# A change to a kernel

A Trainium2 kernel in Tile. Each change is traced through the code before it is run; then its result is given, and at the end why.

## The inputs

From the reference program:

~~~python
D_MODEL = 2048
BATCH = 1
SEQ = 512
DEPTH = 1
D_MIX = D_MODEL
GLA_HEADS = 4
GLA_DK = 64
GLA_DV = 128
GLA_GATE_RANK = 16
GLA_GATE_NORMALIZER = 16.0
HGRN_HEADS = 4
HGRN_DK = 128
HGRN_DV = 128
MLA_HEADS = 8
MLA_Q_RANK = 512
MLA_KV_RANK = 512
MLA_NOPE = 128
MLA_ROPE = 64
MLA_DV = 128
ROPE_THETA = 10000.0
D_FF = -(-8 * D_MODEL // (3 * 256)) * 256
CHUNK = 64
Q_BLOCK = 128
EPS = 1e-6
IN_SIZES = (
    GLA_HEADS * GLA_DK,
    GLA_HEADS * GLA_DK,
    GLA_HEADS * GLA_DV,
    GLA_GATE_RANK,
    GLA_HEADS * GLA_DV,
    HGRN_HEADS * HGRN_DK,
    HGRN_HEADS * HGRN_DK,
    HGRN_HEADS * HGRN_DV,
    HGRN_HEADS * HGRN_DV,
    MLA_Q_RANK,
    MLA_KV_RANK,
    MLA_ROPE,
)
D_IN = sum(IN_SIZES)
kernel_name = "hybrid_gla_hgrn2_mla_sandwich_trunk"
_first_inputs = setup_inputs
_narrow_inputs = setup_inputs
~~~

The reference program's inputs, by name, type and shape:

~~~text
x: float32 [1, 512, 2048]
positions: int32 [1, 512]
attn_pre_norm: float32 [1, 2048]
w_in: float32 [1, 2048, 4688]
gla_gate_w2: float32 [1, 16, 256]
gla_gate_b: float32 [1, 256]
gla_out_norm: float32 [1, 128]
hgrn_lb_logits: float32 [1, 512]
hgrn_out_norm: float32 [1, 128]
mla_q_norm: float32 [1, 512]
mla_wq_b: float32 [1, 512, 1536]
mla_kv_norm: float32 [1, 512]
mla_wkv_b: float32 [1, 512, 2048]
mla_out_norm: float32 [1, 1024]
w_out: float32 [1, 2048, 2048]
attn_post_norm: float32 [1, 2048]
ffn_pre_norm: float32 [1, 2048]
w_gate: float32 [1, 2048, 5632]
w_up: float32 [1, 2048, 5632]
w_down: float32 [1, 5632, 2048]
ffn_post_norm: float32 [1, 2048]
~~~

## The kernel

This version passes the check below. Parts that the changes do not touch are left out, as marked.

~~~python
from contextlib import ExitStack, contextmanager
import numpy as np
import concourse.bass as bass
import concourse.tile as tile
from concourse import mybir
F32 = mybir.dt.float32
F32R = mybir.dt.float32r
I32 = mybir.dt.int32
U8 = mybir.dt.uint8
AF = mybir.ActivationFunctionType
ALU = mybir.AluOpType
PSUM = bass.MemoryType.PSUM
P = 128
S = 512
D = 2048
KT = D // P
DFF = 5632
FT = DFF // P
EPS = 1e-6
NTT = S // P
NU = 62
NMIX = 17
NEXT = 24
NEA = 8
NPRE = 24
NUNIT = FT
NLAST = 6
NWARM = 0
LEVELS = (64, 32, 16, 8, 4, 2, 1)
O_GQ, O_GK, O_GV, O_GLOW, O_GOUT = 0, 256, 512, 1024, 1040
O_HQ, O_HF, O_HI, O_HOUT = 1552, 2064, 2576, 3088
O_QC, O_KVC, O_KPE = 3600, 4112, 4624
C_PRE, C_POST, C_FFN = 0, 16, 32
C_MQ, C_MKV, C_MO = 48, 52, 56
C_GO, C_HO, C_LB, C_GB = 64, 65, 66, 70
C_INVF, C_SGN = 72, 73
NCC = 74
TWO_PI = 2.0 * np.pi
M23 = float(1.5 * 2 ** 23)
M34 = float(1.5 * 2 ** 34)
def _bits12(v):
    m, e = np.frexp(v)
    return float(np.ldexp(np.floor(m * 4096.0), e - 12))
# ... lines 44 to 46 left out
class Net:
    def __init__(self, tc, t, out):
        self.tc = tc
        self.nc = tc.nc
        self.t = t
        self.out = out
        self.uid = 0
    def nm(self, s):
        self.uid += 1
        return f"{s}{self.uid}"
    def u(self, dt=F32):
        return self.U.tile([P, 512], dt, tag="u", name=self.nm("u"))
    def mx(self, dt=F32):
        return self.M.tile([P, 512], dt, tag="m", name=self.nm("m"))
    def sm(self, n=4, dt=F32):
        return self.C.tile([P, 8], dt, tag="small", name=self.nm("sm"), bufs=24)[:, :n]
    def acc(self):
        return self.PA.tile([P, 512], F32, tag="acc", name=self.nm("acc"))
    def aux(self):
        return self.PX.tile([P, 512], F32, tag="aux", name=self.nm("aux"))
    def hp(self, off=40000):
        return self.tc.high_priority(off)
    def wsplit(self, src, n=1024, pool=0):
        nc = self.nc
        with self.hp():
            st = self.R.tile([P, 1024], F32, tag="ws", name=self.nm("ws"), bufs=self.nw[0])[:, :n]
            nc.sync.dma_start(st, src)
            h = self.R.tile([P, 1024], F32R, tag="wh", name=self.nm("wh"), bufs=self.nw[1])[:, :n]
            nc.scalar.activation(h, st, AF.Copy)
            lo = self.R.tile([P, 1024], F32R, tag="wl", name=self.nm("wl"), bufs=self.nw[2])[:, :n]
            d = n - pool
            nc.vector.tensor_tensor(lo[:, :d], st[:, :d], h[:, :d], op=ALU.subtract)
            if pool:
                nc.gpsimd.tensor_tensor(lo[:, d:], st[:, d:], h[:, d:], op=ALU.subtract)
        return h, lo
    def mm3(self, ps, ah, al, bh, bl, start, stop):
        mm = self.nc.tensor.matmul
        mm(ps, lhsT=ah, rhs=bh, start=start, stop=False)
        mm(ps, lhsT=ah, rhs=bl, start=False, stop=False)
        mm(ps, lhsT=al, rhs=bh, start=False, stop=stop)
    def split(self, src, hi=None, lo=None, alloc=None):
        alloc = alloc or self.u
        hi = alloc(F32R) if hi is None else hi
        lo = alloc(F32R) if lo is None else lo
        self.nc.scalar.activation(hi, src, AF.Copy)
        self.nc.vector.tensor_tensor(lo, src, hi, op=ALU.subtract)
        return hi, lo
    def gemm_fm(self, w, blk, xs, evac, ps=None):
        nk = len(xs)
        ps = ps or [self.acc(), self.acc()]
        for kc in range(nk // 4):
            wh, wl = self.wsplit(w[blk, kc])
            for k4 in range(4):
                k = kc * 4 + k4
                xh, xl = xs[k]
                for c in range(2):
                    sl = slice(k4 * 256 + c * P, k4 * 256 + (c + 1) * P)
                    self.mm3(ps[c], wh[:, sl], wl[:, sl], xh, xl, k == 0, k == nk - 1)
        with self.hp():
            for c in range(2):
                evac(c, ps[c])
    def gemm_tm(self, w, blk, xs, evac):
        nk = len(xs)
        ps = [self.acc() for _ in range(NTT)]
        for kc in range(nk // 2):
# ... lines 112 to 120 left out
        with self.hp():
            for tt in range(NTT):
                evac(tt, ps[tt])
    def rstd(self, ss, n, cols, eng=None):
        nc = self.nc
        eng = eng or nc.vector
# ... lines 127 to 144 left out
    def colsum(self, sqs, ps=None):
        ps = self.aux()[:, :NTT] if ps is None else ps
        for tt in range(NTT):
            for i, sq in enumerate(sqs):
                self.nc.tensor.matmul(ps[:, tt:tt + 1], lhsT=sq[:, tt * P:(tt + 1) * P],
                                      rhs=self.one, start=i == 0, stop=i == len(sqs) - 1)
        return ps
    def bcast(self, r):
        ps = self.aux()
        for tt in range(NTT):
            self.nc.tensor.matmul(ps[:, tt * P:(tt + 1) * P],
                                  lhsT=r[:, tt:tt + 1].broadcast_to([P, P]),
                                  rhs=self.ident, start=True, stop=True)
        return ps
    def colrms(self, sqs, n):
        return self.rstd(self.colsum(sqs), n, NTT)
    def run(self, ctx):
        tc, nc, t = self.tc, self.nc, self.t
        E = ctx.enter_context
        self.C = E(tc.tile_pool(name="cst", bufs=1))
        self.U = E(tc.tile_pool(name="uni", bufs=NU))
        self.PA = E(tc.tile_pool(name="pacc", bufs=4, space=PSUM))
        self.PX = E(tc.tile_pool(name="paux", bufs=4, space=PSUM))
        nc.scalar.preload_act_table_set("natural_log_exp_and_others")
        self.consts()
        with self.ring(3, 2, 2), tc.tile_pool(name="mix", bufs=NMIX) as self.M:
            c = lambda shape, dt, name: self.M.tile(shape, dt, name=name, bufs=1)
            self.rmask = c([P, 512], F32, "rmask")
            self.causal = c([P, 640], F32, "causal")
            self.w2 = c([P, 256], F32, "w2")
            self.rbx = c([P, 512], F32, "rbx")
            self.kph = c([P, 512], F32R, "kph")
            self.kpl = c([P, 512], F32R, "kpl")
            self.mixer()
        with self.ring(3, 3, 3), tc.tile_pool(name="ec", bufs=1, reuse_waits="tile") as self.EC:
            self.wout()
        with self.ring(3, 2, 2), tc.tile_pool(name="ext", bufs=NEXT, reuse_waits="tile") as self.M:
            self.down()
    @contextmanager
    def ring(self, *n):
        self.nw = n
        with self.tc.tile_pool(name=self.nm("ring"), bufs=1, reuse_waits="tile") as self.R:
            yield
    def consts(self):
        nc, t = self.nc, self.t
        c = lambda shape, dt, name: self.C.tile(shape, dt, name=name)
        self.col = c([P, NCC], F32, "col")
        nc.scalar.dma_start(self.col, t["cols"])
        self.ident = c([P, P], F32, "ident")
        nc.scalar.dma_start(self.ident, t["ident"])
        self.one = c([P, 1], F32, "one")
        nc.gpsimd.memset(self.one, 1.0)
        self.lmask = c([P, 7 * 64], U8, "lmask")
    def g(self, i):
        return self.col[:, i:i + 1]
    def load_xk(self, k):
        nc, t = self.nc, self.t
        with self.hp():
            st = self.mx()
            nc.sync.dma_start(st, t["xT"][k])
            xh, xl = self.u(F32R), self.u(F32R)
            nc.scalar.activation(xh, st, AF.Copy, scale=self.g(C_PRE + k))
            nc.vector.scalar_tensor_tensor(xl, st, self.g(C_PRE + k), xh,
                                           op0=ALU.mult, op1=ALU.subtract)
            self.x.append((xh, xl))
        if k == 0:
            self.xss = st
# ... lines 212 to 215 left out
    def first_blocks(self, w, evac):
# ... lines 217 to 223 left out
        ps = [[self.acc(), self.acc()] for _ in range(2)]
        for kc in range(KT // 4):
# ... lines 226 to 241 left out
        self.rx = self.C.tile([P, NTT], F32, name="rx")
# ... lines 243 to 254 left out
    def mixer(self):
        nc, t = self.nc, self.t
        wf, wt = t["wf"], t["wt"]
        def scaled(dst, fn=None, mul=None):
            def ev(c, ps):
                o = self.u()
                dst.append(o)
                if mul is None:
                    nc.vector.tensor_tensor(o, ps, self.rbx, op=ALU.mult)
                else:
                    nc.vector.scalar_tensor_tensor(o, ps, mul, self.rbx,
                                                   op0=ALU.mult, op1=ALU.mult)
                if fn is not None:
                    nc.scalar.activation(o, o, fn)
            return ev
        def tokmaj(dst, fn=AF.Copy):
            def ev(tt, ps):
                o = self.u()
                dst.append(o)
                nc.scalar.activation(o, ps, fn, scale=self.rx[:, tt:tt + 1])
            return ev
        hf, hq, hi, gk, gq, gv, qc, kvc = ([] for _ in range(8))
# ... lines 277 to 283 left out
        def hgrn(h):
            k, b = self.hgrn_prep(h, hf[h])
            yield
            yield from self.gla_group(hq[h], k, b, 1.0, [(hi, h, 0, P, 4 + h)], done)
        def gla(p):
            b = self.gla_prep(p, kpe)
            yield
            yield from self.gla_group(gq[p], gk[p], b, 1.0 / 16.0,
                                      [(gv, 2 * p, 0, 64, 2 * p),
                                       (gv, 2 * p + 1, 64, 128, 2 * p + 1)], done)
        def weave(*gens):
            gens = list(gens)
            while gens:
                for g in list(gens):
                    if next(g, 0) == 0:
                        gens.remove(g)
# ... lines 300 to 326 left out
        def finish():
            for idx, o, r in done:
                sg = gates[2 + idx // 4]
                hs = slice(idx % 4 * P, (idx % 4 + 1) * P)
                for c in range(NTT):
                    cs = slice(c * P, (c + 1) * P)
                    nc.vector.scalar_tensor_tensor(o[:, cs], o[:, cs], r[:, c:c + 1],
                                                   sg[c][:, hs], op0=ALU.mult, op1=ALU.mult)
                y[idx] = o
# ... lines 336 to 339 left out
        for kc in range(2, 4):
            for b in range(2):
                self.wout_chunk(y, b, kc, self.wps2[b])
    def prep_lb(self):
        nc = self.nc
        lg = self.col[:, C_LB:C_LB + 4]
        c = lambda n: self.C.tile([P, 4], F32, name=n)
# ... lines 347 to 357 left out
        nc.vector.tensor_scalar(self.lbn, self.lba, -1.0, None, op0=ALU.mult)
    def softlog(self, src, bias=0.0):
        nc = self.nc
        l = self.mx()
        nc.scalar.activation(l, src, AF.Abs, bias=bias)
        nc.scalar.activation(l, l, AF.Exp, scale=-1.0)
        nc.scalar.activation(l, l, AF.Ln, bias=1.0)
        return l
    def scan(self, lg):
        b = self.mx()
        self.nc.vector.tensor_tensor_scan(b, self.rmask, lg, 0.0, op0=ALU.mult, op1=ALU.add)
        return b
    def hgrn_prep(self, h, x):
        nc = self.nc
        l = self.softlog(x)
        nc.vector.scalar_tensor_tensor(x, x, 0.0, l, op0=ALU.min, op1=ALU.subtract)
        nc.vector.tensor_scalar(x, x, self.lbc[:, h:h + 1], None, op0=ALU.add)
        l2 = self.softlog(x, self.lbn[:, h:h + 1])
        nc.vector.scalar_tensor_tensor(l, x, self.lba[:, h:h + 1], l2, op0=ALU.max, op1=ALU.add)
        b = self.scan(l)
        nc.scalar.activation(x, l, AF.Exp)
        nc.vector.tensor_scalar(x, x, -1.0, 1.0, op0=ALU.mult, op1=ALU.add)
        return x, b
    def low80(self):
        nc, t = self.nc, self.t
        ps = self.acc()
        for kc in range(2):
# ... lines 385 to 393 left out
    def gla_prep(self, p, low):
        nc = self.nc
        ps = self.aux()
        nc.tensor.matmul(ps, lhsT=self.w2[64:80, p * P:(p + 1) * P], rhs=low[64:80, :],
                         start=True, stop=True)
        z = self.mx()
        nc.scalar.activation(z, ps, AF.Identity, bias=self.g(C_GB + p))
        l = self.softlog(z)
        nc.vector.scalar_tensor_tensor(z, z, 0.0, l, op0=ALU.min, op1=ALU.subtract)
        return self.scan(z)
    def gla_group(self, q, k, b, esc, heads, done):
# ... lines 405 to 407 left out
        A = []
        for (_, _, p0, p1, _) in heads:
# ... lines 410 to 421 left out
        for li, s in enumerate(LEVELS):
# ... lines 423 to 457 left out
            else:
                qt = self.M.tile([P, 256], F32, tag="qt", name=self.nm("qt"), bufs=4)
# ... lines 460 to 487 left out
        ps = self.aux()
# ... lines 489 to 492 left out
        ps = self.aux()
# ... lines 494 to 497 left out
        st = self.mx()
# ... lines 499 to 505 left out
        ss = self.sm(NTT * nh)
        for hi, (v, vh, p0, p1, idx) in enumerate(heads):
# ... lines 508 to 526 left out
    def rope_tables(self):
# ... lines 528 to 530 left out
        V = nc.vector
# ... lines 532 to 547 left out
        V.tensor_scalar(self.cosT, r, -2.0, 1.0, op0=ALU.mult, op1=ALU.add)
    def rope(self, x, p1, y):
        nc = self.nc
        xs = self.mx()
        for b in range(0, p1, 64):
            nc.scalar.copy(xs[b:b + 32], x[b + 32:b + 64])
            nc.scalar.copy(xs[b + 32:b + 64], x[b:b + 32])
        nc.gpsimd.tensor_tensor(xs[:p1], xs[:p1], self.sinT[:p1], op=ALU.mult)
        nc.vector.tensor_tensor(y[:p1], x[:p1], self.cosT[:p1], op=ALU.mult)
        nc.vector.tensor_tensor(y[:p1], y[:p1], xs[:p1], op=ALU.add)
    def rope_k(self, low):
        nc = self.nc
        y = self.mx()
        self.rope(low, 64, y)
        nc.scalar.copy(y[64:128], y[0:64])
        self.split(y, self.kph, self.kpl)
# ... lines 564 to 573 left out
        ps = self.bcast(self.colrms(sqs[:1], 512))
        for i, x in enumerate(xs):
            nc.vector.scalar_tensor_tensor(x, x, self.g(c0 + i), ps, op0=ALU.mult, op1=ALU.mult)
    def mla(self, qn, kvn, y):
# ... lines 578 to 586 left out
                def ev_v(tt, ps):
                    o = self.u()
                    nc.scalar.copy(o, ps)
                    v.append(o)
# ... lines 591 to 644 left out
        def transp(s, nk):
            pt = self.aux()
            for c in range(0, nk, P):
                nc.tensor.transpose(pt[:, c:c + P], s[:, c:c + P], self.ident)
            pT = self.mx()
            nc.scalar.copy(pT[:, :nk], pt[:, :nk])
            return pT
# ... lines 652 to 678 left out
        NUN = 8 * NTT
# ... lines 680 to 693 left out
    def wout_chunk(self, y, b, kc, ps, ts=slice(0, S)):
        wh, wl = self.wsplit(self.t["wo"][b, kc])
        for k4 in range(4):
            k = kc * 4 + k4
            yh, yl = y[k]
            for c in range(2):
                sl = slice(k4 * 256 + c * P, k4 * 256 + (c + 1) * P)
                self.mm3(ps[c][:, ts], wh[:, sl], wl[:, sl], yh[:, ts], yl[:, ts],
                         k % 8 == 0, k % 8 == 7)
# ... lines 703 to 719 left out
    def wout(self):
        tc, nc = self.tc, self.nc
        p2 = self.wps2
        self.ms = []
        with ExitStack() as ea:
            self.M = ea.enter_context(tc.tile_pool(name="ea", bufs=NEA, reuse_waits="tile"))
            with self.hp():
                for b in range(2):
                    for c in range(2):
                        m, q = self.u(), self.mx()
                        nc.scalar.copy(m, self.wps[b][c])
                        nc.vector.tensor_copy(q, p2[b][c])
                        self.ms.append(m)
                        p2[b][c] = q
            with tc.manual_schedule(engines={mybir.EngineType.PE, mybir.EngineType.DVE,
                                             mybir.EngineType.Activation, mybir.EngineType.Pool}):
                self.bridge(p2, ea)
    def ev(self):
        return self.EC.tile([P, 256], F32, tag="ev", name=self.nm("ev"), bufs=5)
    def gv(self):
        return self.EC.tile([P, 512], F32, tag="g", name=self.nm("g"), bufs=4)
    def bridge(self, q01, ea):
        tc, nc, t, y = self.tc, self.nc, self.t, self.y
        H = (slice(0, 256), slice(256, 512))
        tt_ = nc.vector.tensor_tensor
        x2d, hd, pcd = t["x2d"], t["hd"], t["pcd"]
        ss = self.C.tile([P, 16], F32, name="ss2")
        mss = self.mx()
        ps, rs, sqs = {}, {}, {}
        hq = lambda: self.M.tile([P, 256], F32, tag="hq", name=self.nm("hq"), bufs=12)
        rm = [self.EC.tile([P, 256], F32, name=f"rm{i}") for i in range(2)]
        r2 = [self.EC.tile([P, 256], F32, name=f"r2{i}") for i in range(2)]
        def ocolsum():
            rs["o"] = self.colsum([self.ssum])
        def orstd():
            rs["o"] = self.rstd(rs["o"], 1024, NTT)
        def obcast():
            rs["o"] = self.bcast(rs["o"])
        def ocopy():
            self.rbm = self.u()
            nc.scalar.copy(self.rbm, rs["o"])
        def ofix(k):
            m, q = self.ms[k], q01[k // 2][k % 2]
            nc.gpsimd.tensor_tensor(q, q, self.rbm, op=ALU.mult)
            nc.gpsimd.tensor_tensor(m, m, q, op=ALU.add)
            sq = mss if k == 0 else q
            nc.scalar.activation(sq, m, AF.Square)
            if k:
                nc.gpsimd.tensor_tensor(mss, mss, sq, op=ALU.add)
        def wout_mm(b, kc, hf):
            def f(wh, wl):
                if kc % 2 == 0:
                    al = self.aux if kc else self.acc
                    ps[b, hf, kc // 2] = al()[:, :256], al()[:, :256]
                p = ps[b, hf, kc // 2]
                for k4 in range(4):
                    k = kc * 4 + k4
                    yh, yl = y[k]
                    for c in range(2):
                        sl = slice(k4 * 256 + c * P, k4 * 256 + (c + 1) * P)
                        self.mm3(p[c], wh[:, sl], wl[:, sl], yh[:, H[hf]], yl[:, H[hf]],
                                 k % 8 == 0, k % 8 == 7)
            return f
        def evac(b, hf):
            if hf == 0:
                self.ms += [self.u(), self.u()]
            for c in range(2):
                m = self.ms[2 * b + c][:, H[hf]]
                tt_(m, ps[b, hf, 1][c], self.rbm[:, H[hf]], op=ALU.mult)
                tt_(m, m, ps[b, hf, 0][c], op=ALU.add)
            sqs[b, hf] = []
            for c in range(2):
                sq = hq()
                nc.scalar.activation(sq, self.ms[2 * b + c][:, H[hf]], AF.Square)
                if b < 7:
                    nc.gpsimd.tensor_tensor(mss[:, H[hf]], mss[:, H[hf]], sq, op=ALU.add)
                sqs[b, hf].append(sq)
        def colsum(hf):
            p = self.aux()
            for i in range(2):
                tt = 2 * hf + i
                ws = [mss[:, tt * P:(tt + 1) * P]]
                ws += [q[:, i * P:(i + 1) * P] for q in sqs[7, hf]]
                for j, wq in enumerate(ws):
                    nc.tensor.matmul(p[:, i:i + 1], lhsT=wq, rhs=self.one,
                                     start=j == 0, stop=j == len(ws) - 1)
            rs[hf] = p[:, :2]
        def rstd(hf):
            rs[hf] = self.rstd(rs[hf], D, 2)
        def bcast(hf):
            p = self.aux()
            for i in range(2):
                nc.tensor.matmul(p[:, i * P:(i + 1) * P],
                                 lhsT=rs[hf][:, i:i + 1].broadcast_to([P, P]),
                                 rhs=self.ident, start=True, stop=True)
            rs[hf] = p[:, :256]
        def rcopy(dst, hf):
            nc.scalar.copy(dst[hf], rs[hf])
        xr = {}
        def xload(hf, k):
            xr[k] = hq()
            nc.sync.dma_start(xr[k], t["xT"][k][:, H[hf]])
        def xk(hf, k):
            m, x = self.ms[k][:, H[hf]], xr.pop(k)
            nc.vector.scalar_tensor_tensor(m, m, self.g(C_POST + k), rm[hf],
                                           op0=ALU.mult, op1=ALU.mult)
            nc.gpsimd.tensor_tensor(m, x, m, op=ALU.add)
        trp = {}
        def tr(kq, tt):
            p = trp[kq, tt] = self.aux()
            for k4 in range(4):
                nc.tensor.transpose(p[:, k4 * P:(k4 + 1) * P],
                                    self.ms[kq * 4 + k4][:, tt * P:(tt + 1) * P], self.ident)
        def trout(kq, tt):
            p = trp.pop((kq, tt))
            o, q = self.mx(), self.mx()
            nc.vector.tensor_copy(o, p)
            nc.sync.dma_start(x2d[tt, kq], o)
            nc.scalar.activation(q, p, AF.Square, accum_out=ss[:, 4 * tt + kq:4 * tt + kq + 1])
        def rstd2(hf):
            r = self.sm(2)
            nc.vector.reduce_sum(r, ss[:, 8 * hf:8 * hf + 8].rearrange("p (t k) -> p t k", t=2),
                                 axis=mybir.AxisListType.X)
            rs[hf] = self.rstd(r, D, 2)
        A = {n: [None] * 8 for n in ("A11", "A12", "A22", "S1", "S2", "S3", "S4")}
        def asplit(n, k, x):
            a = A[n][k] = self.u(F32R)
            nc.scalar.activation(a[:, :256], x, AF.Copy)
            tt_(a[:, 256:], x, a[:, :256], op=ALU.subtract)
        def uk(hf, k):
            m = self.ms[k][:, H[hf]]
            nc.vector.scalar_tensor_tensor(m, m, self.g(C_FFN + k), r2[hf],
                                           op0=ALU.mult, op1=ALU.mult)
            if hf == 0:
                asplit(("A11", "A12")[k // 8], k % 8, m)
        sv = {}
        def spair(k, part):
            a11, a21 = (self.ms[k][:, h] for h in H)
            a12, a22 = (self.ms[k + 8][:, h] for h in H)
            if part == 0:
                s1, s2, s3 = hq(), hq(), hq()
                tt_(s3, a11, a21, op=ALU.subtract)
                tt_(s1, a21, a22, op=ALU.add)
                asplit("S3", k, s3)
                tt_(s2, s1, a11, op=ALU.subtract)
                asplit("S1", k, s1)
                sv[k] = s2
            else:
                s4, s2 = hq(), sv.pop(k)
                tt_(s4, a12, s2, op=ALU.subtract)
                asplit("S2", k, s2)
                asplit("S4", k, s4)
                asplit("A22", k, a22)
        un = [{} for _ in range(NUNIT)]
        cnt = [0]
        wgu = t["wgu"]
        def raw(pool, tag, u, q):
            st = pool.tile([P, 1024], F32, tag=tag, name=self.nm(tag), bufs=3)
            nc.sync.dma_start(st, wgu[u, q])
            return st
        def sp(x, pool=0):
            h = self.R.tile([P, 1024], F32R, tag="wh", name=self.nm("wh"), bufs=self.nw[1])
            nc.scalar.activation(h, x, AF.Copy)
            lo = self.R.tile([P, 1024], F32R, tag="wl", name=self.nm("wl"), bufs=self.nw[2])
            d = 1024 - pool
            tt_(lo[:, :d], x[:, :d], h[:, :d], op=ALU.subtract)
            if pool:
                nc.gpsimd.tensor_tensor(lo[:, d:], x[:, d:], h[:, d:], op=ALU.subtract)
            return h, lo
        def tmp():
            return self.EB.tile([P, 1024], F32, tag="wt", name=self.nm("wt"), bufs=4)
        def tdiff(u, o, a, b):
            d = un[u]
            d[o] = tmp()
            tt_(d[o], d[a], d[b], op=ALU.subtract)
        def early(u, n):
            d = un[u]
            if n == 1:
                d["11"] = raw(self.R, "ws", u, 0)
            elif n == 2:
                d["21"] = raw(self.R, "ws", u, 1)
            elif n == 6:
                tdiff(u, "t2", "22", "t1")
            elif n == 7:
                tdiff(u, "t3", "22", "12")
            elif n == 3:
                tdiff(u, "t4", "t2", "21")
        def start(u):
            d = un[u]
            if u < NPRE:
                d["11"] = raw(self.R, "ws", u, 0)
            d["12"] = raw(self.EB, "wsx", u, 2)
            d["22"] = raw(self.EB, "wsx", u, 3)
            if u < NPRE:
                d["21"] = raw(self.R, "ws", u, 1)
                d["p1"], d["g"] = self.ev(), self.gv()
                nc.sync.dma_start(d["p1"], pcd[u, 0])
                nc.sync.dma_start(d["g"][:, :256], pcd[u, 1])
            tdiff(u, "t1", "12", "11")
        SRC = {1: "11", 2: "21", 6: "t2", 7: "t3", 5: "t1", 3: "22", 4: "t4"}
        KIND = {1: "A11", 2: "A12", 3: "S4", 4: "A22", 5: "S1", 6: "S2", 7: "S3"}
        def prod(u, n, pre):
            def f(wh, wl):
                cnt[0] += 1
                p = (self.acc if pre or cnt[0] % 2 else self.aux)()[:, :256]
                for k in range(8):
                    a, c = A[KIND[n]][k], slice(k * P, (k + 1) * P)
                    self.mm3(p, wh[:, c], wl[:, c], a[:, :256], a[:, 256:], k == 0, k == 7)
                un[u][n] = p
            return f
        def pevac(u, n, pre):
            d = un[u]
            p = d.pop(n)
            if n == 1:
                d["p1"] = self.ev()
                nc.scalar.copy(d["p1"], p)
                if pre:
                    nc.sync.dma_start(pcd[u, 0], d["p1"])
            elif n == 2:
                if pre:
                    c = self.ev()
                    tt_(c, p, d["p1"], op=ALU.add)
                    nc.sync.dma_start(pcd[u, 1], c)
                else:
                    d["g"] = self.gv()
                    tt_(d["g"][:, :256], p, d["p1"], op=ALU.add)
            elif n == 6:
                d["u2"] = self.ev()
                tt_(d["u2"], p, d["p1"], op=ALU.add)
            elif n == 7:
                d["u3"] = self.ev()
                tt_(d["u3"], p, d["u2"], op=ALU.add)
            elif n == 5:
                d["v"], d["u4"] = self.gv(), self.ev()
                tt_(d["u4"], p, d["u2"], op=ALU.add)
                tt_(d["v"][:, 256:], p, d["u3"], op=ALU.add)
            elif n == 3:
                tt_(d["v"][:, :256], p, d["u4"], op=ALU.add)
            else:
                tt_(d["g"][:, 256:], d["u3"], p, op=ALU.subtract)
                nc.scalar.activation(d["g"], d["g"], AF.Silu)
        def hout(u):
            d = un[u]
            tt_(d["v"], d["v"], d["g"], op=ALU.mult)
            nc.sync.dma_start(hd[u], d["v"])
            un[u] = None
        items = [(lambda b=b, kc=kc: self.wsplit(t["wo"][b, kc], 1024, 256), wout_mm(b, kc, hf))
                 for hf in range(2) for b in range(2, 8) for kc in range(4)]
        NB = 24
        pre_, post = {}, {}
        def at(d, i, f, *args):
            d.setdefault(i, []).append((f, args))
        at(post, 0, ocolsum)
        at(pre_, 2, orstd)
        at(post, 3, obcast)
        at(pre_, 5, ocopy)
        for k in range(4):
            at(pre_, 5 + 2 * k, ofix, k)
        for hf in range(2):
            o = hf * NB
            for b in range(2, 8):
                at(pre_, o + 4 * (b - 2) + 5, evac, b, hf)
            z = o + NB
            at(post, z + 1, colsum, hf)
            at(pre_, z + 3, rstd, hf)
            at(post, z + 4, bcast, hf)
            at(pre_, z + 6, rcopy, rm, hf)
            for k in range(KT):
                at(pre_, z + 4 + k // 2, xload, hf, k)
                at(pre_, z + 6 + k // 2, xk, hf, k)
            for kq in range(4):
                for tt in range(2):
                    at(post, z + 8 + 2 * kq, tr, kq, 2 * hf + tt)
                    at(pre_, z + 9 + 2 * kq + tt, trout, kq, 2 * hf + tt)
            at(pre_, z + 17, rstd2, hf)
            at(post, z + 18, bcast, hf)
            at(pre_, z + 20, rcopy, r2, hf)
            if hf == 0:
                for k in range(KT):
                    at(pre_, z + 20 + k // 2, uk, hf, k)
            else:
                for k in range(8):
                    at(pre_, z + 20 + 3 * k, uk, hf, k)
                    at(pre_, z + 20 + 3 * k, uk, hf, k + 8)
                    at(pre_, z + 21 + 3 * k, spair, k, 0)
                    at(pre_, z + 22 + 3 * k, spair, k, 1)
        for u0 in range(0, NPRE, 3):
            for n in (1, 2):
                for u in range(u0, min(u0 + 3, NPRE)):
                    i = len(items)
                    items.append((lambda u=u, n=n: self.wsplit(wgu[u, n - 1], 1024, 256),
                                  prod(u, n, True)))
                    at(pre_, i + 1, pevac, u, n, True)
        npre = len(items)
        tops = {}
        for u in range(NUNIT):
            for n in ((6, 7, 5, 3, 4) if u < NPRE else (1, 2, 6, 7, 5, 3, 4)):
                i = len(items)
                if n == 6:
                    at(tops, i - 1, start, u)
                at(tops, i, early, u, n)
                items.append((lambda u=u, n=n: sp(un[u][SRC[n]]), prod(u, n, False)))
                at(pre_, i + 1, pevac, u, n, False)
            at(pre_, i + 2, hout, u)
        ready = []
        nt = 0
        for i in range(len(items) + 2):
            for f, args in sorted(pre_.get(i, ()), key=lambda v: v[0] is not rcopy):
                f(*args)
            strassen = i + 2 >= npre
            if strassen and not nt:
                nt = npre - 1
                ea.close()
                self.EB = ea.enter_context(tc.tile_pool(name="eb", bufs=1, reuse_waits="tile"))
            while strassen and nt <= i + 3:
                for f, args in tops.get(nt, ()):
                    f(*args)
                nt += 1
            while len(ready) <= min(i + 2, len(items) - 1):
                ready.append(items[len(ready)][0]())
            if i < len(items):
                items[i][1](*ready[i])
                ready[i] = None
            for f, args in post.get(i, ()):
                f(*args)
    def down(self):
        nc, t = self.nc, self.t
        hs = []
        def load(k):
            h = self.u() if k < NU - 34 else self.mx()
            nc.sync.dma_start(h, t["hd"][k])
            hs.append(h)
        for k in range(4):
            load(k)
        gr, x2 = [], {}
        def loads():
            for i in range(4):
                gr.append(self.u())
                nc.scalar.dma_start(gr[i], t["grow"][:, i * 512:(i + 1) * 512].broadcast_to([P, 512]))
            for tt in range(NTT):
                for c in range(4):
                    x2[tt, c] = self.u()
                    nc.scalar.dma_start(x2[tt, c], t["x2d"][tt, c])
        fg, ssc = {}, {}
        def evac(p, tt, ps):
            if p == 0:
                ssc[tt] = self.C.tile([P, 4], F32, name=f"ssc{tt}")
            for c in range(2):
                cc = p * 2 + c
                f = self.u()
                nc.scalar.activation(f, ps[c], AF.Square, accum_out=ssc[tt][:, cc:cc + 1])
                nc.vector.tensor_tensor(f, ps[c], gr[cc], op=ALU.mult)
                fg[tt, cc] = f
        for p in range(2):
            ps = {tt: (self.acc(), self.aux()) for tt in range(NTT)}
            nlast = NLAST if p else 0
            for k in range(FT - nlast):
                wh, wl = self.wsplit(t["wd"][p, k])
                if p == 0 and k + 4 < FT:
                    load(k + 4)
                with self.hp():
                    hh, hl = self.split(hs[k], alloc=self.mx if p or k > 16 else self.u)
                if p == 0 and k == 24:
                    loads()
                for tt in range(NTT):
                    ts = slice(tt * P, (tt + 1) * P)
                    for c in range(2):
                        cs = slice(c * 512, (c + 1) * 512)
                        self.mm3(ps[tt][c], hh[:, ts], hl[:, ts], wh[:, cs], wl[:, cs],
                                 k == 0, k == FT - 1)
            if not p:
                for tt in range(NTT):
                    evac(p, tt, ps[tt])
                continue
            last = []
            for k in range(FT - nlast, FT):
                with self.hp():
                    st = self.R.tile([P, 1024], F32, tag="ws", name=self.nm("ws"), bufs=self.nw[0])
                    nc.sync.dma_start(st, t["wd"][p, k])
                    last.append((self.split(hs[k], alloc=self.mx), [self.split(st[:, :512]),
                                                     self.split(st[:, 512:])]))
            for tt in range(NTT):
                ts = slice(tt * P, (tt + 1) * P)
                for i, ((hh, hl), w) in enumerate(last):
                    for c in range(2):
                        self.mm3(ps[tt][c], hh[:, ts], hl[:, ts], *w[c], False, i == nlast - 1)
                evac(p, tt, ps[tt])
                ss = self.sm(1)
                nc.vector.reduce_sum(ss, ssc[tt], axis=mybir.AxisListType.X)
                r = self.rstd(ss, D, 1)
                for cc in range(4):
                    nc.vector.scalar_tensor_tensor(fg[tt, cc], fg[tt, cc], r, x2[tt, cc],
                                                   op0=ALU.mult, op1=ALU.add)
                    nc.sync.dma_start(self.out[tt * P:(tt + 1) * P, cc * 512:(cc + 1) * 512],
                                      fg[tt, cc])
def _fm(w, cols=None):
    if cols is not None:
        w = w[:, cols]
    k, n = w.shape
    return np.ascontiguousarray(
        w.reshape(k // 512, 4, P, n // 256, 256).transpose(3, 0, 2, 1, 4)
    ).reshape(n // 256, k // 512, P, 1024)
def _tm(w, cols):
    w = w[:, cols]
    k, n = w.shape
    return np.ascontiguousarray(
        w.reshape(k // 256, 2, P, n // 512, 512).transpose(3, 0, 2, 1, 4)
    ).reshape(n // 512, k // 256, P, 1024)
def _r(a, n):
    return np.arange(a, a + n)
def _layout(i):
# ... lines 1131 to 1161 left out
    T = lambda n: f[n][0].reshape(-1, P).T
    invf = np.float32(10000.0) ** (-np.arange(0, 64, 2, dtype=np.float32) / np.float32(64.0))
    sgn = np.where(np.arange(P) % 64 < 32, -1.0, 1.0).astype(np.float32)
    a["cols"] = np.ascontiguousarray(np.concatenate([
        T("attn_pre_norm"), T("attn_post_norm"), T("ffn_pre_norm"), T("mla_q_norm"),
        T("mla_kv_norm"), T("mla_out_norm"), T("gla_out_norm"), T("hgrn_out_norm"),
        T("hgrn_lb_logits"), T("gla_gate_b"), np.tile(invf, 4)[:, None], sgn[:, None]], axis=1))
# ... lines 1169 to 1177 left out
def kernel(**inputs):
# ... lines 1179 to 1182 left out
    t = {n: nc.dram_tensor(n + "_in", v.shape, mybir.dt.from_np(v.dtype),
                           kind="ExternalInput").ap() for n, v in arrays.items()}
    for n, shape in (("x2d", (4, 4, P, 512)), ("hd", (FT, P, 512)), ("pcd", (NPRE, 2, P, 256))):
        t[n] = nc.dram_tensor(n, shape, F32, kind="Internal").ap()
    out = nc.dram_tensor("out_y", (S, D), F32, kind="ExternalOutput").ap()
# ... lines 1188 to 1192 left out
~~~

## The check

Each version is built for the chip and then run in the instruction-level simulator with its race detector on. The run must end, and the outputs must be finite and agree with the reference within bounds. A version can fail by a data race, a semaphore race, a deadlock, NaN or inf, wrong values, a read of memory that it has not written, or a refusal by the build. The simulator fills memory that was never written with NaN and refuses most reads of bytes that still belong to an earlier tile. Tile gives a tile its slot at its first write; tiles of one tag take their slots in the order in which the code first writes them, while other ready work may be reordered; a deadlock over slots is found when the kernel is built. The race detector takes semaphore waits and drains, with what follows from them, as order. Queue order serves between TensorE's matmuls and transposes, except in the row-tile case below; on another engine it does not order a compute instruction's write after an earlier compute instruction's read, whatever the distance. It also counts as data races, when nothing orders them, two engines on one PSUM bank and 32-partition quadrant, reads included; two matmuls from different row tiles of one tiling mode into one bank and quadrant; and two Pool instructions in which different Q7 cores both read or both write the same 16 partitions, the cores being counted from each operand's start partition. A wait on an engine's compute instruction covers its earlier compute instructions. Most reads of SBUF or PSUM bytes last written under another tensor's name are refused, padding included.

## Change 1, to the kernel above

~~~diff
--- before.py
+++ after.py
@@ -1,4 +1,4 @@
-from contextlib import ExitStack, contextmanager
+from contextlib import ExitStack
 import numpy as np
 import concourse.bass as bass
 import concourse.tile as tile
@@ -19,10 +19,12 @@
 EPS = 1e-6
 NTT = S // P
 NU = 62
-NMIX = 17
-NEXT = 24
+NMIX = 15
+NEXT = 22
+NR = 3
+NHU = 30
 NEA = 8
-NPRE = 24
+NPRE = 26
 NUNIT = FT
 NLAST = 6
 NWARM = 0
@@ -59,26 +61,34 @@
     def mx(self, dt=F32):
         return self.M.tile([P, 512], dt, tag="m", name=self.nm("m"))
     def sm(self, n=4, dt=F32):
-        return self.C.tile([P, 8], dt, tag="small", name=self.nm("sm"), bufs=24)[:, :n]
+        return self.C.tile([P, 8], dt, tag="small", name=self.nm("sm"), bufs=20)[:, :n]
     def acc(self):
         return self.PA.tile([P, 512], F32, tag="acc", name=self.nm("acc"))
     def aux(self):
         return self.PX.tile([P, 512], F32, tag="aux", name=self.nm("aux"))
     def hp(self, off=40000):
         return self.tc.high_priority(off)
-    def wsplit(self, src, n=1024, pool=0):
+    def wload(self, src, n=1024):
+        st = self.R.tile([P, 1024], F32, tag="ws", name=self.nm("ws"), bufs=NR)[:, :n]
+        self.nc.sync.dma_start(st, src)
+        return st
+    def whi(self, st, n=1024):
+        h = self.R.tile([P, 1024], F32R, tag="wh", name=self.nm("wh"), bufs=NR)[:, :n]
+        self.nc.scalar.activation(h, st, AF.Copy)
+        return h
+    def wlo(self, st, h, n=1024, pool=0):
         nc = self.nc
+        lo = self.R.tile([P, 1024], F32R, tag="wl", name=self.nm("wl"), bufs=NR)[:, :n]
+        d = n - pool
+        nc.vector.tensor_tensor(lo[:, :d], st[:, :d], h[:, :d], op=ALU.subtract)
+        if pool:
+            nc.gpsimd.tensor_tensor(lo[:, d:], st[:, d:], h[:, d:], op=ALU.subtract)
+        return lo
+    def wsplit(self, src, n=1024):
         with self.hp():
-            st = self.R.tile([P, 1024], F32, tag="ws", name=self.nm("ws"), bufs=self.nw[0])[:, :n]
-            nc.sync.dma_start(st, src)
-            h = self.R.tile([P, 1024], F32R, tag="wh", name=self.nm("wh"), bufs=self.nw[1])[:, :n]
-            nc.scalar.activation(h, st, AF.Copy)
-            lo = self.R.tile([P, 1024], F32R, tag="wl", name=self.nm("wl"), bufs=self.nw[2])[:, :n]
-            d = n - pool
-            nc.vector.tensor_tensor(lo[:, :d], st[:, :d], h[:, :d], op=ALU.subtract)
-            if pool:
-                nc.gpsimd.tensor_tensor(lo[:, d:], st[:, d:], h[:, d:], op=ALU.subtract)
-        return h, lo
+            st = self.wload(src, n)
+            h = self.whi(st, n)
+            return h, self.wlo(st, h, n)
     def mm3(self, ps, ah, al, bh, bl, start, stop):
         mm = self.nc.tensor.matmul
         mm(ps, lhsT=ah, rhs=bh, start=start, stop=False)
@@ -162,12 +172,13 @@
         tc, nc, t = self.tc, self.nc, self.t
         E = ctx.enter_context
         self.C = E(tc.tile_pool(name="cst", bufs=1))
+        self.R = E(tc.tile_pool(name="ring", bufs=1))
         self.U = E(tc.tile_pool(name="uni", bufs=NU))
         self.PA = E(tc.tile_pool(name="pacc", bufs=4, space=PSUM))
         self.PX = E(tc.tile_pool(name="paux", bufs=4, space=PSUM))
         nc.scalar.preload_act_table_set("natural_log_exp_and_others")
         self.consts()
-        with self.ring(3, 2, 2), tc.tile_pool(name="mix", bufs=NMIX) as self.M:
+        with tc.tile_pool(name="mix", bufs=NMIX) as self.M:
             c = lambda shape, dt, name: self.M.tile(shape, dt, name=name, bufs=1)
             self.rmask = c([P, 512], F32, "rmask")
             self.causal = c([P, 640], F32, "causal")
@@ -176,15 +187,10 @@
             self.kph = c([P, 512], F32R, "kph")
             self.kpl = c([P, 512], F32R, "kpl")
             self.mixer()
-        with self.ring(3, 3, 3), tc.tile_pool(name="ec", bufs=1, reuse_waits="tile") as self.EC:
+        with tc.tile_pool(name="ec", bufs=1, reuse_waits="tile") as self.EC:
             self.wout()
-        with self.ring(3, 2, 2), tc.tile_pool(name="ext", bufs=NEXT, reuse_waits="tile") as self.M:
+        with tc.tile_pool(name="ext", bufs=NEXT, reuse_waits="tile") as self.M:
             self.down()
-    @contextmanager
-    def ring(self, *n):
-        self.nw = n
-        with self.tc.tile_pool(name=self.nm("ring"), bufs=1, reuse_waits="tile") as self.R:
-            yield
     def consts(self):
         nc, t = self.nc, self.t
         c = lambda shape, dt, name: self.C.tile(shape, dt, name=name)
@@ -746,9 +752,12 @@
         ss = self.C.tile([P, 16], F32, name="ss2")
         mss = self.mx()
         ps, rs, sqs = {}, {}, {}
+        pre_, post, cur = {}, {}, [0]
         hq = lambda: self.M.tile([P, 256], F32, tag="hq", name=self.nm("hq"), bufs=12)
         rm = [self.EC.tile([P, 256], F32, name=f"rm{i}") for i in range(2)]
         r2 = [self.EC.tile([P, 256], F32, name=f"r2{i}") for i in range(2)]
+        def at(d, i, f, *args):
+            d.setdefault(i, []).append((f, args))
         def ocolsum():
             rs["o"] = self.colsum([self.ssum])
         def orstd():
@@ -783,10 +792,11 @@
         def evac(b, hf):
             if hf == 0:
                 self.ms += [self.u(), self.u()]
+            m = [self.ms[2 * b + c][:, H[hf]] for c in range(2)]
             for c in range(2):
-                m = self.ms[2 * b + c][:, H[hf]]
-                tt_(m, ps[b, hf, 1][c], self.rbm[:, H[hf]], op=ALU.mult)
-                tt_(m, m, ps[b, hf, 0][c], op=ALU.add)
+                tt_(m[c], ps[b, hf, 1][c], self.rbm[:, H[hf]], op=ALU.mult)
+            for c in range(2):
+                tt_(m[c], m[c], ps[b, hf, 0][c], op=ALU.add)
             sqs[b, hf] = []
             for c in range(2):
                 sq = hq()
@@ -833,9 +843,9 @@
         def trout(kq, tt):
             p = trp.pop((kq, tt))
             o, q = self.mx(), self.mx()
-            nc.vector.tensor_copy(o, p)
+            nc.scalar.copy(o, p)
             nc.sync.dma_start(x2d[tt, kq], o)
-            nc.scalar.activation(q, p, AF.Square, accum_out=ss[:, 4 * tt + kq:4 * tt + kq + 1])
+            nc.scalar.activation(q, o, AF.Square, accum_out=ss[:, 4 * tt + kq:4 * tt + kq + 1])
         def rstd2(hf):
             r = self.sm(2)
             nc.vector.reduce_sum(r, ss[:, 8 * hf:8 * hf + 8].rearrange("p (t k) -> p t k", t=2),
@@ -845,7 +855,7 @@
         def asplit(n, k, x):
             a = A[n][k] = self.u(F32R)
             nc.scalar.activation(a[:, :256], x, AF.Copy)
-            tt_(a[:, 256:], x, a[:, :256], op=ALU.subtract)
+            at(pre_, cur[0] + 1, tt_, a[:, 256:], x, a[:, :256], ALU.subtract)
         def uk(hf, k):
             m = self.ms[k][:, H[hf]]
             nc.vector.scalar_tensor_tensor(m, m, self.g(C_FFN + k), r2[hf],
@@ -873,19 +883,6 @@
         un = [{} for _ in range(NUNIT)]
         cnt = [0]
         wgu = t["wgu"]
-        def raw(pool, tag, u, q):
-            st = pool.tile([P, 1024], F32, tag=tag, name=self.nm(tag), bufs=3)
-            nc.sync.dma_start(st, wgu[u, q])
-            return st
-        def sp(x, pool=0):
-            h = self.R.tile([P, 1024], F32R, tag="wh", name=self.nm("wh"), bufs=self.nw[1])
-            nc.scalar.activation(h, x, AF.Copy)
-            lo = self.R.tile([P, 1024], F32R, tag="wl", name=self.nm("wl"), bufs=self.nw[2])
-            d = 1024 - pool
-            tt_(lo[:, :d], x[:, :d], h[:, :d], op=ALU.subtract)
-            if pool:
-                nc.gpsimd.tensor_tensor(lo[:, d:], x[:, d:], h[:, d:], op=ALU.subtract)
-            return h, lo
         def tmp():
             return self.EB.tile([P, 1024], F32, tag="wt", name=self.nm("wt"), bufs=4)
         def tdiff(u, o, a, b):
@@ -893,29 +890,27 @@
             d[o] = tmp()
             tt_(d[o], d[a], d[b], op=ALU.subtract)
         def early(u, n):
-            d = un[u]
-            if n == 1:
-                d["11"] = raw(self.R, "ws", u, 0)
-            elif n == 2:
-                d["21"] = raw(self.R, "ws", u, 1)
+            if n < 3:
+                un[u][SRC[n]] = self.wload(wgu[u, n - 1])
             elif n == 6:
                 tdiff(u, "t2", "22", "t1")
             elif n == 7:
                 tdiff(u, "t3", "22", "12")
             elif n == 3:
                 tdiff(u, "t4", "t2", "21")
-        def start(u):
+        def raws(u):
             d = un[u]
             if u < NPRE:
-                d["11"] = raw(self.R, "ws", u, 0)
-            d["12"] = raw(self.EB, "wsx", u, 2)
-            d["22"] = raw(self.EB, "wsx", u, 3)
+                d["11"] = self.wload(wgu[u, 0])
+            for q in (2, 3):
+                st = self.EB.tile([P, 1024], F32, tag="wsx", name=self.nm("wsx"), bufs=3)
+                nc.sync.dma_start(st, wgu[u, q])
+                d["12" if q == 2 else "22"] = st
             if u < NPRE:
-                d["21"] = raw(self.R, "ws", u, 1)
+                d["21"] = self.wload(wgu[u, 1])
                 d["p1"], d["g"] = self.ev(), self.gv()
                 nc.sync.dma_start(d["p1"], pcd[u, 0])
                 nc.sync.dma_start(d["g"][:, :256], pcd[u, 1])
-            tdiff(u, "t1", "12", "11")
         SRC = {1: "11", 2: "21", 6: "t2", 7: "t3", 5: "t1", 3: "22", 4: "t4"}
         KIND = {1: "A11", 2: "A12", 3: "S4", 4: "A22", 5: "S1", 6: "S2", 7: "S3"}
         def prod(u, n, pre):
@@ -937,9 +932,8 @@
                     nc.sync.dma_start(pcd[u, 0], d["p1"])
             elif n == 2:
                 if pre:
-                    c = self.ev()
-                    tt_(c, p, d["p1"], op=ALU.add)
-                    nc.sync.dma_start(pcd[u, 1], c)
+                    tt_(d["p1"], p, d["p1"], op=ALU.add)
+                    nc.sync.dma_start(pcd[u, 1], d["p1"])
                 else:
                     d["g"] = self.gv()
                     tt_(d["g"][:, :256], p, d["p1"], op=ALU.add)
@@ -950,11 +944,11 @@
                 d["u3"] = self.ev()
                 tt_(d["u3"], p, d["u2"], op=ALU.add)
             elif n == 5:
-                d["v"], d["u4"] = self.gv(), self.ev()
-                tt_(d["u4"], p, d["u2"], op=ALU.add)
+                d["v"] = self.gv()
+                tt_(d["v"][:, :256], p, d["u2"], op=ALU.add)
                 tt_(d["v"][:, 256:], p, d["u3"], op=ALU.add)
             elif n == 3:
-                tt_(d["v"][:, :256], p, d["u4"], op=ALU.add)
+                tt_(d["v"][:, :256], p, d["v"][:, :256], op=ALU.add)
             else:
                 tt_(d["g"][:, 256:], d["u3"], p, op=ALU.subtract)
                 nc.scalar.activation(d["g"], d["g"], AF.Silu)
@@ -963,12 +957,9 @@
             tt_(d["v"], d["v"], d["g"], op=ALU.mult)
             nc.sync.dma_start(hd[u], d["v"])
             un[u] = None
-        items = [(lambda b=b, kc=kc: self.wsplit(t["wo"][b, kc], 1024, 256), wout_mm(b, kc, hf))
+        items = [(lambda b=b, kc=kc: self.wload(t["wo"][b, kc]), wout_mm(b, kc, hf), 256)
                  for hf in range(2) for b in range(2, 8) for kc in range(4)]
         NB = 24
-        pre_, post = {}, {}
-        def at(d, i, f, *args):
-            d.setdefault(i, []).append((f, args))
         at(post, 0, ocolsum)
         at(pre_, 2, orstd)
         at(post, 3, obcast)
@@ -989,26 +980,25 @@
                 at(pre_, z + 6 + k // 2, xk, hf, k)
             for kq in range(4):
                 for tt in range(2):
-                    at(post, z + 8 + 2 * kq, tr, kq, 2 * hf + tt)
-                    at(pre_, z + 9 + 2 * kq + tt, trout, kq, 2 * hf + tt)
-            at(pre_, z + 17, rstd2, hf)
-            at(post, z + 18, bcast, hf)
-            at(pre_, z + 20, rcopy, r2, hf)
+                    at(post, z + 9 + 2 * kq, tr, kq, 2 * hf + tt)
+                    at(pre_, z + 10 + 2 * kq + tt, trout, kq, 2 * hf + tt)
+            at(pre_, z + 18, rstd2, hf)
+            at(post, z + 19, bcast, hf)
+            at(pre_, z + 21, rcopy, r2, hf)
             if hf == 0:
                 for k in range(KT):
-                    at(pre_, z + 20 + k // 2, uk, hf, k)
+                    at(pre_, z + 21 + k // 2, uk, hf, k)
             else:
                 for k in range(8):
-                    at(pre_, z + 20 + 3 * k, uk, hf, k)
-                    at(pre_, z + 20 + 3 * k, uk, hf, k + 8)
-                    at(pre_, z + 21 + 3 * k, spair, k, 0)
-                    at(pre_, z + 22 + 3 * k, spair, k, 1)
-        for u0 in range(0, NPRE, 3):
+                    at(pre_, z + 21 + 3 * k, uk, hf, k)
+                    at(pre_, z + 21 + 3 * k, uk, hf, k + 8)
+                    at(pre_, z + 22 + 3 * k, spair, k, 0)
+                    at(pre_, z + 23 + 3 * k, spair, k, 1)
+        for u0 in range(0, NPRE, 4):
             for n in (1, 2):
-                for u in range(u0, min(u0 + 3, NPRE)):
+                for u in range(u0, min(u0 + 4, NPRE)):
                     i = len(items)
-                    items.append((lambda u=u, n=n: self.wsplit(wgu[u, n - 1], 1024, 256),
-                                  prod(u, n, True)))
+                    items.append((lambda u=u, n=n: self.wload(wgu[u, n - 1]), prod(u, n, True), 256))
                     at(pre_, i + 1, pevac, u, n, True)
         npre = len(items)
         tops = {}
@@ -1016,37 +1006,44 @@
             for n in ((6, 7, 5, 3, 4) if u < NPRE else (1, 2, 6, 7, 5, 3, 4)):
                 i = len(items)
                 if n == 6:
-                    at(tops, i - 1, start, u)
+                    at(tops, i - 2, raws, u)
+                    at(tops, i - 1, tdiff, u, "t1", "12", "11")
                 at(tops, i, early, u, n)
-                items.append((lambda u=u, n=n: sp(un[u][SRC[n]]), prod(u, n, False)))
+                items.append((lambda u=u, n=n: un[u][SRC[n]], prod(u, n, False), 0))
                 at(pre_, i + 1, pevac, u, n, False)
             at(pre_, i + 2, hout, u)
-        ready = []
+        srcs, his, los = [], [], []
         nt = 0
         for i in range(len(items) + 2):
+            cur[0] = i
+            n = min(i + 3, len(items))
+            while len(srcs) < n:
+                srcs.append(items[len(srcs)][0]())
+            while len(his) < n:
+                his.append(self.whi(srcs[len(his)]))
             for f, args in sorted(pre_.get(i, ()), key=lambda v: v[0] is not rcopy):
                 f(*args)
-            strassen = i + 2 >= npre
-            if strassen and not nt:
-                nt = npre - 1
+            if i + 5 == npre:
+                nt = npre - 2
                 ea.close()
                 self.EB = ea.enter_context(tc.tile_pool(name="eb", bufs=1, reuse_waits="tile"))
-            while strassen and nt <= i + 3:
+            while nt and nt <= i + 3:
                 for f, args in tops.get(nt, ()):
                     f(*args)
                 nt += 1
-            while len(ready) <= min(i + 2, len(items) - 1):
-                ready.append(items[len(ready)][0]())
+            while len(los) < n:
+                j = len(los)
+                los.append(self.wlo(srcs[j], his[j], 1024, items[j][2]))
             if i < len(items):
-                items[i][1](*ready[i])
-                ready[i] = None
+                items[i][1](his[i], los[i])
+                his[i] = los[i] = srcs[i] = None
             for f, args in post.get(i, ()):
                 f(*args)
     def down(self):
         nc, t = self.nc, self.t
         hs = []
         def load(k):
-            h = self.u() if k < NU - 34 else self.mx()
+            h = self.u() if k < NHU else self.mx()
             nc.sync.dma_start(h, t["hd"][k])
             hs.append(h)
         for k in range(4):
@@ -1094,8 +1091,7 @@
             last = []
             for k in range(FT - nlast, FT):
                 with self.hp():
-                    st = self.R.tile([P, 1024], F32, tag="ws", name=self.nm("ws"), bufs=self.nw[0])
-                    nc.sync.dma_start(st, t["wd"][p, k])
+                    st = self.wload(t["wd"][p, k])
                     last.append((self.split(hs[k], alloc=self.mx), [self.split(st[:, :512]),
                                                      self.split(st[:, 512:])]))
             for tt in range(NTT):
~~~

### Trace

1. The diff, in order.
 - Constants: `NMIX` 17 to 15, `NEXT` 24 to 22, new `NR = 3` and `NHU = 30`, `NPRE` 24 to 26. The `small` tag has 20 buffers.
 - `wsplit` becomes `wload`, `whi` and `wlo`, on tags `ws`, `wh`, `wl` with 3 slots each. `self.R` is one pool for the whole kernel and `ring` is gone.
 - `evac` issues two multiplies and then two adds. `trout` copies PSUM on ScalarE and squares the SBUF copy.
 - `asplit` writes the high half at once and puts the low half into `pre_[cur[0] + 1]`.
 - `raw` and `sp` go; `raws` moves one index earlier and `t1` becomes its own entry. `pevac` reuses `p1` and `v` in place of `c` and `u4`.
 - The transposes, `rstd2`, `bcast`, `rcopy`, `uk` and `spair` move one index later. Pre units go in groups of four.
 - The main loop fills `srcs`, `his` and `los` separately, and closes `ea` at `i + 5 == npre`. `down` uses `NHU` and `wload`.

2. Space. The `down` phase takes 62 × 2 KiB for `uni`, 9 × 4 KiB for the ring and 22 × 2 KiB for `ext`: 204 KiB plus `cst`. The bridge phase takes 124 + 36 + 17 (`ec`) + 28 (`ea`) = 205 KiB plus `cst`, in both versions. `down` is therefore below a total that already fits. The mixer phase shows 124 + 36 + 30 + 11.5 + 4 = 205.5 KiB plus `cst`. Further mix tiles may stand in left-out lines, so that total cannot be formed and stays open.

3. `trout`. Does the new square read something unwritten? `nc.scalar.copy(o, p)` writes all of `o` and the square reads `o`; Tile supplies the wait between them. The DMA only reads `o`. This closes.

4. `evac`. Both multiplies write `m[c]` before the adds read it, and the two `m` are distinct tiles. The PSUM operands are one per instruction, as the Trainium skill requires of VectorE (at most one tensor input from PSUM). This closes.

5. `pevac` in place. For `n == 2` in a pre unit, `tt_(d["p1"], p, d["p1"], ...)` overwrites bytes that the DMA to `pcd[u, 0]` reads. Tile tracks that write after read and waits. For `n == 5`, `v[:, :256]` gets p + u2 and `n == 3` adds to it, which is the old sum. Four pre units hold four `p1` tiles in a tag of 5. This also closes.

6. The transition. `npre` = 48 + 2 × 26 = 100, so at i = 95 `nt` becomes 98 and `ea` closes. The last `spair` is at 48 + 23 + 21 = 92, and its deferred entries run at 93. No `hq` or `mx` user follows the close.
 At i = 95, `raws(0)` takes `ws` tiles for "11" and "21" after source 97. Source 98 is loaded at i = 96 and source 99 at i = 97. With three slots, source 99 can take the slot of "11", whose last reader `t1` is `tops[99]`, run at i = 96. No cycle appears. "21" lives until `t4` at `tops[103]`, run at i = 100; `raws(1)` follows it in the same list.

7. Strassen sources. At iteration i, `srcs` fetches item i + 2 before that iteration's tops; tops through i + 2 ran at i − 1. Item 100 needs `t2`, which `early(0, 6)` makes at `tops[100]`, run at i = 97; the fetch is at i = 98. The lookup closes. For `wt`, `t1(1)` at `tops[104]` runs at i = 101, and `t1(0)` had its last read in `wlo` of item 102 at i = 100. Four slots suffice. For `wsx`, 12(0) is last read by `t3` at i = 98 and `raws(1)` runs at i = 100, so three suffice.
 The first u ≥ 26 has items 1, 2, 6 at b, b + 1, b + 2; `early(u, 1)` precedes `raws` in `tops[b]`, and `t1` in `tops[b + 1]` finds "11". This holds to the last unit.

8. The deferred low half. The lines are `nc.scalar.activation(a[:, :256], x, AF.Copy)` and `at(pre_, cur[0] + 1, tt_, a[:, 256:], x, a[:, :256], ALU.subtract)`. Does every low half get written before the first product reads it?
 For hf = 0, z = 24, and the schedule is `at(pre_, z + 21 + k // 2, uk, hf, k)`.
 - k = 0, 1: high half at 45, low half at 46.
 - k = 4, 5: high half at 47, low half at 48.
 - k = 6, 7: high half at 45 + 3 = 48, low half at 49.

 The item list before the pre products has 2 × 6 × 4 = 48 entries, indices 0 to 47. Item 48 is therefore `prod(0, 1, True)`, with `KIND[1]` = "A11".

9. Iteration i = 48. `cur[0] = 48`. The entries of `pre_[48]` run: the low halves of k = 4, 5 and `uk(0, 6)`, `uk(0, 7)`. Each of those last two calls `self.u(F32R)`, writes `a[:, :256]` on ScalarE and appends its subtraction to `pre_[49]`.
 Then, in the same iteration, `items[i][1](his[i], los[i])` emits the product. Its loop `for k in range(8)` calls `self.mm3(p, ..., a[:, :256], a[:, 256:], ...)`, whose second matmul takes `rhs=bl`, the low half. For k = 6 and k = 7, `A["A11"][k][:, 256:]` has no writer issued yet.
 Could Tile put the write first? It derives order from the accesses as traced, so a write traced after the read becomes a write after read, and the matmul keeps its place ahead. Nor can manual ordering on PE and DVE reverse that. The old schedule ran k = 6, 7 at 44 + 3 = 47 with both halves at once, so item 48 was covered. The move to z + 21 and the deferral together lose two iterations.

10. What those bytes hold. Each `a` is a new tile of tag `u`, in one of the 62 `uni` slots. Only its first 256 columns are written under its name. The other 256 are either never written, or last written under a previous tile's name. The check refuses the latter, and NaN fills the former.

11. The same pattern recurs with A12. k = 14, 15 get the high half at 45 + 7 = 52 and the low half at 53, while item 52 is `prod(0, 2, True)` and reads all eight. The S and A22 splits finish at 93, well before item 100, so those are in time.

12. Weighing. Places 3 to 7 close on the printed lines, and the mixer space total stays open. The fault at i = 48 follows from fixed indices and holds on every schedule. The forecast is that the simulator refuses a matmul of the first pre product, at k = 6, for reading the low half of an `A11` tile before any write to it.

Verdict before the run: it reads memory that it has not written, or goes out of bounds (chance of passing: 4 in 100).

### Result

The version read memory that it had not written, or went out of bounds.

~~~text
RuntimeError: Attempt to read data for sbuf tensor u1439_7575 (id: 1172) accessed memory that's potentially conflicting with
  - u971_4980 (line 60, 
~~~

## Trying a fix

Steps 8 to 11 name this fault. The message refuses a read of u1439_7575 (id 1172), by them likely an `A11` tile, in bytes of the older u971_4980. "line 60" stands in the latter's cut entry. Packing `uk` tighter meets both deadlines and keeps the deferral.

~~~diff
--- before.py
+++ after.py
@@ -988,5 +988,5 @@
             if hf == 0:
                 for k in range(KT):
-                    at(pre_, z + 21 + k // 2, uk, hf, k)
+                    at(pre_, z + 21 + k // 3, uk, hf, k)
             else:
                 for k in range(8):
~~~

With z = 24, k = 6 and 7 run at 47 and their low halves in `pre_[48]`, before item 48 is emitted. k = 15 runs at 50, its low half at 51, before item 52. Through 47, nine A tiles stand instead of six. With up to 32 y tiles, 16 `ms` tiles and a few likely others, that stays within 62. `rcopy` still comes first at 45. A fault hidden in the later Strassen part remains the main risk. Chance of passing: 85 in 100.

The patched version passed the check.

The run confirms that the tighter packing puts every low half ahead of the product that reads it; the patched version was not run on a chip. It cures the fault and keeps both the deferral and the later `rcopy`. It gives up spacing: up to three `uk` calls share an index, and A tiles take their slots earlier. "A few likely others" was a guess at left-out lines, and the pass shows only that the slots sufficed.

## Why change 1 failed

Tile takes dependences from accesses in traced order, so a read emitted before its write gets no wait on it. The refused read and the patched run agree with that. Before the change, `asplit` wrote both halves in one call, and `uk` at `z + 20 + k // 2` ended at 47 for the first eight tiles and at 51 for the next eight, before items 48 and 51. There the second group was first read by item 51, because pre units went in groups of three: its last tile came in `pre_[51]`, ahead of the product of the same iteration. After the change, the low halves of k = 6, 7 come in `pre_[49]`, after item 48, and those of k = 14, 15 in `pre_[53]`, after item 52.

A chip would be harmed (not run): the code emits the matmul ahead of the subtraction, so it multiplies stale columns.

The trace in hindsight. The trace's forecast was right, and steps 8, 9 and 11 decided it: the deciding indices hold, and the patched version passed once both late groups were early enough. Step 2 left the mixer total open; the version built and reached the simulator, so it fit, and no slot deadlock was found at build. Of step 10's two outcomes, the refusal of an earlier tile's bytes came. The message does not print step 12's "at k = 6", which stays likely. The pass also bears out steps 3 to 7: no second fault showed in the later Strassen part.

To carry over. When a schedule of indexed callbacks defers part of a tile's write by one iteration, recompute for the last k the iteration of that late write and compare it with the first consumer's item index, counting that the product is emitted after `pre_` of the same iteration.
